# A change to a kernel

A Trainium2 kernel in Tile. Each change is traced through the code before it is run; then its result is given, and at the end why.

## The inputs

From the reference program:

~~~python
D_MODEL = 1024
BATCH = 1
SEQ = 512
DEPTH = 1
GRID_W = 64
CTX_LEN = 256
RET_W = D_MODEL // 2
RET_HEADS = 4
RET_HEAD_DIM = RET_W // RET_HEADS
RET_CHUNK = 128
ROPE_BASE = 10000.0
ROPE_FREQS = RET_HEAD_DIM // 4
FNET_W = D_MODEL // 4
FNET_GROUPS = 4
FNET_GROUP_DIM = FNET_W // FNET_GROUPS
GMLP_W = D_MODEL // 4
GMLP_GROUPS = 4
GMLP_GROUP_DIM = GMLP_W // GMLP_GROUPS
GMLP_CHUNK = 128
N_BRANCH = 3
D_FF = 4 * D_MODEL
EPS = 1e-6
IN_W = 4 * RET_W + FNET_W + 2 * GMLP_W + N_BRANCH * D_MODEL
IN_SPLITS = (RET_W, 2 * RET_W, 3 * RET_W, 4 * RET_W, 4 * RET_W + FNET_W,
             4 * RET_W + FNET_W + GMLP_W, 4 * RET_W + FNET_W + 2 * GMLP_W)
kernel_name = "hybrid_retention_fourier_sgu_prefix_dit"
_first_inputs = setup_inputs
_narrow_inputs = setup_inputs
~~~

The reference program's inputs, by name, type and shape:

~~~text
x: float32 [1, 512, 1024]
c: float32 [1, 1024]
ctx: float32 [1, 256, 1024]
c_ctx: float32 [1024]
w_mod: float32 [1, 1024, 6144]
b_mod: float32 [1, 6144]
g_pre_mix: float32 [1, 1024]
g_post_mix: float32 [1, 1024]
g_pre_mlp: float32 [1, 1024]
g_post_mlp: float32 [1, 1024]
w_in: float32 [1, 1024, 5888]
ret_decay_logit: float32 [1, 2, 4]
sgu_w_s: float32 [1, 4, 128, 128]
sgu_b_s: float32 [1, 4, 128]
sgu_norm: float32 [1, 256]
w_branch_a: float32 [1, 512, 1024]
w_branch_b: float32 [1, 256, 1024]
w_branch_c: float32 [1, 256, 1024]
w_out: float32 [1, 1024, 1024]
w_up: float32 [1, 1024, 4096]
w_down: float32 [1, 4096, 1024]
~~~

## The kernel

This version passes the check below. Parts that the changes do not touch are left out, as marked.

~~~python
from contextlib import ExitStack
import numpy as np
import concourse.bass as bass
import concourse.tile as tile
from concourse import mybir
from concourse._compat import with_exitstack
F32 = mybir.dt.float32
F32R = mybir.dt.float32r
BF16 = mybir.dt.bfloat16
F16 = mybir.dt.float16
AF = mybir.ActivationFunctionType
ALU = mybir.AluOpType
AX = mybir.AxisListType
P = 128
D = 1024
KT = D // P
L = 512
LC = 256
H = 4
HD = 128
EPS = 1e-6
@with_exitstack
def kernel_body(ctx: ExitStack, tc: tile.TileContext, i: dict, out: bass.AP):
    nc = tc.nc
    V, S, PE, G = nc.vector, nc.scalar, nc.tensor, nc.gpsimd
    const = ctx.enter_context(tc.tile_pool(name="const", bufs=1))
    slot_pool = ctx.enter_context(tc.tile_pool(name="slots", bufs=28))
    aux_pool = ctx.enter_context(tc.tile_pool(name="aux", bufs=9))
    raw_pool = ctx.enter_context(tc.tile_pool(name="raw", bufs=3))
    hi_pool = ctx.enter_context(tc.tile_pool(name="whi", bufs=3))
    lo_pool = ctx.enter_context(tc.tile_pool(name="wlo", bufs=3))
    work = ctx.enter_context(tc.tile_pool(name="work", bufs=5))
    small = ctx.enter_context(tc.tile_pool(name="small", bufs=1))
    psum = ctx.enter_context(tc.tile_pool(name="psum", bufs=8, space=bass.MemoryType.PSUM))
    def slot(shape, dt, name):
        return slot_pool.tile(shape, dt, name=name, tag="s")
    def aux(shape, dt, name):
        return aux_pool.tile(shape, dt, name=name, tag="a")
    def bank(name="ps"):
        return psum.tile([P, 512], F32, name=name, tag="ps")
    def tmp(name, n=512):
        return work.tile([P, n], F32, name=name, tag="t")
    def f32(ap):
        return ap.bitcast(F32)
    ctx.enter_context(tc.manual_schedule(engines={mybir.EngineType.PE, mybir.EngineType.SP}))
    plan = ([("kq", k) for k in range(KT)] + [("u", 0), ("u", 1), ("vs", 0), ("vs", 1), ("f", 0), ("f", 1)]
            + [("gate", 0)] + [("v", a) for a in range(4)] + [("gate", 1)] + [("dft_l", a) for a in range(4)] + [("gate", 2)]
            + [("v", a) for a in range(4, 8)] + [("k", a) for a in range(4)])
    for h in range(H):
        plan += [("g", h), ("gate", 3 + 2 * h), ("gate", 4 + 2 * h)]
    for n in range(11, 24):
        plan += [("gate", n)] + ([("out", n - 16)] if 16 <= n < 20 else [])
    plan += [("abc", m) for m in range(KT)] + [("out", m) for m in range(4, KT)]
    plan += [("upr", k) for k in range(KT)] + [("up", KT + m) for m in range(KT)]
    for q in range(1, 4):
        plan += [("down", KT * (q - 1) + m) for m in range(KT)]
        plan += [("up", KT * (q + 1) + m) for m in range(KT)] if q < 3 else []
    plan += [("down", 24 + m) for m in range(KT)]
    index = {key: n for n, key in enumerate(plan)}
    place = {("out", m): aux for m in range(4)}
    place[("out", 7)] = slot
    place.update({("upr", k): aux if 2 <= k <= 5 else slot for k in range(KT)})
    place.update({("down", 24 + m): slot for m in range(6)})
    source = {"kq": "w_kq", "u": "w_u", "vs": "w_vs", "f": "w_f", "gate": "w_gate", "v": "w_v", "dft_l": "dft_l",
              "k": "w_k", "g": "w_g", "out": "w_out", "abc": "w_abc", "upr": "w_up0", "up": "w_up", "down": "w_down"}
    ready = {}
    fetched = [0]
    latest = [None]
    def fetch(later=False):
        key = plan[fetched[0]]
        fetched[0] += 1
        where = place.get(key)
        size = 516 if key[0] == "dft_l" else 1024
        raw = raw_pool.tile([P, size], F32, name="raw", tag="raw")
        nc.sync.dma_start(out=raw, in_=i[source[key[0]]][{"v": key[1] % 4, "up": key[1] - KT}.get(key[0], key[1])])
        hi = where([P, 1024], F32R, "rhi") if where else hi_pool.tile([P, size], F32R, name="whi", tag="whi")
        with tc.high_priority(offset=30):
            S.activation(out=hi, in_=raw, func=AF.Copy)
        lo = where([P, 1024], F32R, "rlo") if where else lo_pool.tile([P, size], F32R, name="wlo", tag="wlo")
        ready[key] = (hi, lo)
        rest = lambda: V.tensor_tensor(out=lo, in0=raw, in1=f32(hi), op=ALU.subtract)
        if later:
            return rest
        with tc.high_priority(offset=30):
            return rest()
    def prefetch(kind, n):
        while fetched[0] <= index[kind, n]:
            fetch()
    def chunk(kind, n, ahead=2):
        key = (kind, n)
        while fetched[0] < min(len(plan), index[key] + 1 + ahead):
            fetch()
        return ready.pop(key)
    def split(dst_hi, dst_lo, src):
        S.activation(out=dst_hi, in_=src, func=AF.Copy)
        V.tensor_tensor(out=dst_lo, in0=src, in1=f32(dst_hi), op=ALU.subtract)
    def mm3(ps, w, x, first, last):
        PE.matmul(ps, w[0], x[0], start=first, stop=False)
        PE.matmul(ps, w[0], x[1], start=False, stop=False)
        latest[0] = PE.matmul(ps, w[1], x[0], start=False, stop=last)
    def hl(t, sl=slice(None)):
        return t[:, 0, sl], t[:, 1, sl]
    def product(ps, w, xs_, sl=slice(None)):
        for k in range(KT):
            ks = slice(128 * k, 128 * k + 128)
            mm3(ps, (w[0][:, ks], w[1][:, ks]), hl(xs_[k], sl), k == 0, k == KT - 1)
    xs, wmod1 = [], []
    def load_x(a):
        t = slot([P, 2, L], F32, "x")
        nc.sync.dma_start(out=t, in_=i["xT"][:, 2 * a:2 * a + 2, :])
        xs.append(t)
    def xk(k):
        return xs[k // 2][:, k % 2, :]
    def load_wmod1(k, j):
        if j == 1:
            wmod1.append({})
        wmod1[k][j] = slot([P, D], F32, "wmod1")
        nc.sync.dma_start(out=wmod1[k][j], in_=i["w_modT"][j, k])
    ones_r = const.tile([P, P], F32R, name="ones")
    G.memset(f32(ones_r), 1.0)
    ones = f32(ones_r)
    eps_c = const.tile([P, 1], F32, name="eps_c")
    G.memset(eps_c, EPS)
    eps_h = const.tile([P, 1], F32, name="eps_h")
    G.memset(eps_h, -0.5 * EPS)
    probe = const.tile([P, 1], F32, name="probe")
    prologue = tc.manual_schedule(engines={mybir.EngineType.DVE, mybir.EngineType.Activation, mybir.EngineType.Pool})
    prologue.__enter__()
    c8 = aux([8, 2 * P + KT], F32, "c8")
    nc.scalar.dma_start(out=c8, in_=i["c"])
    c8, sel = c8[:, 0:2 * P].rearrange("a (j p) -> a j p", j=2), c8[:, 2 * P:]
    vecs = const.tile([P, 10, KT], F32, name="vecs")
    nc.gpsimd.dma_start(out=vecs, in_=i["vecs"])
    xl = small.tile([P, 8], F32, name="xl")
    nc.gpsimd.dma_start(out=xl, in_=i["logit"])
    G_PRE, G_POST, G_PRE2, G_POST2 = range(6, 10)
    for a in range(4):
# ... lines 138 to 140 left out
    def keep_warm(n):
        ps = bank("warm")
        for _ in range(n):
            PE.matmul(ps, ones, ones.unsqueeze(1).broadcast_to([P, 4, P]), start=True, stop=True)
    s8 = aux([8, 2, P], F32, "s8")
    def silu8():
        S.activation(out=s8, in_=c8, func=AF.Sigmoid)
        V.tensor_tensor(out=s8, in0=s8, in1=c8, op=ALU.mult)
    def spread(j):
        pbs = [bank(), bank()]
        for k in range(KT):
            PE.matmul(pbs[k // 4][:, 128 * (k % 4):128 * (k % 4) + 128], sel[:, k:k + 1].broadcast_to([KT, P]), s8[:, j],
                      start=True, stop=True)
        return pbs
    def keep(dst, pbs, hhs=range(2)):
        for hh in hhs:
            S.copy(out=dst[:, 512 * hh:512 * hh + 512], in_=pbs[hh])
    def rstd(sums, n, size, r, between=None):
        step = size // len(sums)
        r0, w, a = tmp("r0", size), tmp("w", size), tmp("a", size)
        cuts = [slice(step * e, step * e + step) for e in range(len(sums))]
        for sl, ss in zip(cuts, sums):
            S.activation(out=r0[:, sl], in_=ss, func=AF.Abs_reciprocal_sqrt, scale=1.0 / n, bias=eps_c)
            if between:
                S.activation(out=w[:, sl], in_=ss, func=AF.Identity, scale=-0.5 / n, bias=eps_h)
            else:
                V.tensor_scalar(out=w[:, sl], in0=ss, scalar1=-0.5 / n, scalar2=-0.5 * EPS, op0=ALU.mult, op1=ALU.add)
        for sl in cuts:
            S.activation(out=a[:, sl], in_=r0[:, sl], func=AF.Square)
        if between:
            between()
        for sl in cuts:
            V.tensor_tensor(out=a[:, sl], in0=a[:, sl], in1=w[:, sl], op=ALU.mult)
        for sl in cuts:
            V.scalar_tensor_tensor(out=r[:, sl], in0=a[:, sl], scalar=1.5, in1=r0[:, sl], op0=ALU.add, op1=ALU.mult)
    cb = const.tile([P, D], F32, name="cb")
    mod = const.tile([P, 6, KT], F32, name="mod")
    modc = const.tile([P, 2, KT], F32, name="modc")
    gs1 = const.tile([P, KT], F32, name="gs1")
    gs1c = const.tile([P, KT], F32, name="gs1c")
    def matvec(wt, cvec, bias_col, dst_col, keep=False):
        prod = work.tile([P, D], BF16, name="prod", tag="t") if keep else wt
        return V.tensor_tensor_reduce(out=prod, in0=wt, in1=cvec, scale=1.0, scalar=bias_col,
                               op0=ALU.mult, op1=ALU.add, accum_out=dst_col)
    def scale_col(dst, sc, g):
        V.scalar_tensor_tensor(out=dst, in0=sc, scalar=1.0, in1=g, op0=ALU.add, op1=ALU.mult)
    def scaled(xr, x, gs, r):
        V.scalar_tensor_tensor(out=xr, in0=x, scalar=gs, in1=r, op0=ALU.mult, op1=ALU.mult)
    def shifted(hi, lo, xr, sh):
        S.activation(out=hi, in_=xr, func=AF.Identity, bias=sh)
        return lambda: V.scalar_tensor_tensor(out=lo, in0=xr, scalar=sh, in1=f32(hi), op0=ALU.add, op1=ALU.subtract)
    def matvec1(k, j):
        matvec(wmod1[k][j], cb, vecs[:, j, k:k + 1], mod[:, j, k:k + 1], keep=True)
        if j == 1:
            scale_col(gs1[:, k:k + 1], mod[:, 1, k:k + 1], vecs[:, G_PRE, k:k + 1])
    S.activation(out=probe, in_=eps_c, func=AF.Sigmoid)
    ssx = [bank("ssx")[:, 0:256] for _ in range(2)]
    def x_squares(a):
        sq = aux([P, 2, L], F32, "sq")
        if a < 3:
            S.activation(out=sq[:, 0], in_=xs[a][:, 0], func=AF.Square)
            V.tensor_tensor(out=sq[:, 1], in0=xs[a][:, 1], in1=xs[a][:, 1], op=ALU.mult)
        else:
            S.activation(out=sq, in_=xs[a], func=AF.Square)
        V.tensor_tensor(out=sq[:, 0], in0=sq[:, 0], in1=sq[:, 1], op=ALU.add)
        for e in range(2):
            PE.matmul(ssx[e], ones, sq[:, 0, 256 * e:256 * e + 256], start=a == 0, stop=a == 3)
    keep_warm(3)
    silu8()
    pbs = spread(0)
    x_squares(0)
    S.activation(out=probe, in_=eps_c, func=AF.Abs_reciprocal_sqrt)
# ... lines 213 to 216 left out
    matvec1(0, 1)
    rx = aux([P, L], F32, "rx")
    rstd(ssx, D, L, rx, lambda: matvec1(0, 0))
    ccb = aux([P, D], F32, "ccb")
    pbc = spread(1)
    keep_warm(3)
    hs = []
    def scale_x(k, parts=1):
        xr = tmp("xr")
        for e in range(parts):
            sl = slice(L // parts * e, L // parts * (e + 1))
            scaled(xr[:, sl], xk(k)[:, sl], gs1[:, k:k + 1], rx[:, sl])
        return xr
    def make_h(k, xr, parts=1):
        h = slot([P, 2, L], F32R, "h")
        hs.append(h)
        cuts = [slice(L // parts * e, L // parts * (e + 1)) for e in range(parts)]
        rests = [shifted(h[:, 0, sl], h[:, 1, sl], xr[:, sl], mod[:, 0, k:k + 1]) for sl in cuts]
        return lambda: [rest() for rest in rests]
    lg = const.tile([P, 8], F32, name="lg")
    lgn = const.tile([P, 8], F32, name="lgn")
    def log_sigmoid():
        ax, y, z, z2, pp = (small.tile([P, 8], F32, name=f"ls{n}", tag=f"v{n}") for n in range(5))
        G.tensor_scalar(out=ax, in0=xl, scalar1=-1.0, scalar2=None, op0=ALU.mult)
        V.tensor_tensor(out=ax, in0=ax, in1=xl, op=ALU.max)
        yield
        S.activation(out=y, in_=ax, func=AF.Exp, scale=-1.0)
        yield
        V.tensor_scalar(out=z, in0=y, scalar1=2.0, scalar2=None, op0=ALU.add)
        V.reciprocal(out=z, in_=z)
        G.tensor_tensor(out=z, in0=z, in1=y, op=ALU.mult)
        G.tensor_tensor(out=z2, in0=z, in1=z, op=ALU.mult)
        G.tensor_scalar(out=pp, in0=z2, scalar1=1.0 / 23.0, scalar2=None, op0=ALU.mult)
        for n in range(21, 1, -2):
            G.tensor_scalar(out=pp, in0=pp, scalar1=1.0 / n, scalar2=None, op0=ALU.add)
            G.tensor_tensor(out=pp, in0=pp, in1=z2, op=ALU.mult)
        G.tensor_scalar(out=pp, in0=pp, scalar1=1.0, scalar2=None, op0=ALU.add)
        G.tensor_tensor(out=pp, in0=pp, in1=z, op=ALU.mult)
        G.tensor_scalar(out=pp, in0=pp, scalar1=-2.0, scalar2=None, op0=ALU.mult)
        G.tensor_scalar(out=xl, in0=xl, scalar1=0.0, scalar2=None, op0=ALU.min)
        G.tensor_tensor(out=lg, in0=xl, in1=pp, op=ALU.add)
        G.tensor_scalar(out=lgn, in0=lg, scalar1=-1.0, scalar2=None, op0=ALU.mult)
# ... lines 259 to 263 left out
    xr = scale_x(0, 2)
# ... lines 265 to 300 left out
    def background(n=1):
        for _ in range(n):
            if bg:
                j, k = bg.pop(0)
                t = raw_pool.tile([P, D], F32, name="wmod2", tag="wmod2", bufs=2)
                load = nc.gpsimd.dma_start(out=t, in_=i["w_modT"][j, k])
                tc.add_manual_dep(load.ins, latest[0].ins.name,
                                  mybir.DependencyInfo(mybir.DependencyClass.Sync, mybir.DependencyReason.DATA))
                loaded.append((t, j, k))
            if len(loaded) > 1 or (loaded and not bg):
                t, j, k = loaded.pop(0)
                matvec(t, cb, vecs[:, j, k:k + 1], mod[:, j, k:k + 1])
    kq_rot = [None] * H
    def rope(n):
        if n < H:
            kq_rot[n] = slot([P, 2, L], F32, "kq")
        table, dst, ps = (tabk, tabq)[n // H], kq_rot[n % H][:, n // H], kq[n]
        b = tmp("rb")
        with tc.high_priority(offset=60):
            V.tensor_tensor(out=dst, in0=ps, in1=table[:, 0], op=ALU.mult)
        S.copy(out=b[0:64], in_=ps[64:128])
        S.copy(out=b[64:128], in_=ps[0:64])
        V.tensor_tensor(out=b, in0=b, in1=table[:, 1], op=ALU.mult)
        V.tensor_tensor(out=dst, in0=dst, in1=b, op=ALU.add)
    hcs, xcs = [], []
    def context_matvec(k):
        with tc.issue_after(last_split.ins):
            for j in range(2):
                matvec(wmod1[k][j], ccb, vecs[:, j, k:k + 1], modc[:, j, k:k + 1])
        scale_col(gs1c[:, k:k + 1], modc[:, 1, k:k + 1], vecs[:, G_PRE, k:k + 1])
    def context_load():
        for a in range(2):
            t = aux([P, 4, LC], F32, "xc")
            nc.sync.dma_start(out=t, in_=i["ctxT"][:, 4 * a:4 * a + 4, :])
            xcs.append(t)
        acc = tmp("sqc_sum").rearrange("p (a c) -> p a c", a=2)
        for a in range(2):
            sq = aux([P, 4, LC], F32, "sqc")
            S.activation(out=sq, in_=xcs[a], func=AF.Square)
            V.tensor_tensor(out=sq[:, 0:2], in0=sq[:, 0:2], in1=sq[:, 2:4], op=ALU.add)
            V.tensor_tensor(out=acc[:, a], in0=sq[:, 0], in1=sq[:, 1], op=ALU.add)
        return acc
    rc = aux([P, LC], F32, "rc")
    def context_rstd(acc):
        ssc = bank()
        for a in range(2):
            PE.matmul(ssc[:, 0:LC], ones, acc[:, a], start=a == 0, stop=a == 1)
        rstd([ssc[:, 0:LC]], D, LC, rc)
    def context_h(k):
        xr = tmp("xrc", LC)
        scaled(xr, xcs[k // 4][:, k % 4], gs1c[:, k:k + 1], rc)
        if k % 2 == 0:
            t = slot([P, 2, 2, LC], F32R, "hc")
            hcs.extend([t[:, 0], t[:, 1]])
        shifted(hcs[k][:, 0], hcs[k][:, 1], xr, modc[:, 0, k:k + 1])()
    ug = slot([P, 2, L], F32, "ug")
    def u_proj(j):
        ps = bank()
        product(ps, chunk("u", j), hs)
        S.activation(out=ug[:, j], in_=ps, func=AF.Gelu_apprx_tanh)
# ... lines 361 to 382 left out
    def f_proj(j):
        ps = bank()
        product(ps, chunk("f", j), hs)
        t = slot([P, 2, L], F32R, "fT")
        split(t[:, 0], t[:, 1], ps)
        fT.append(t)
    gsil = {}
    def g_proj(h):
        ps = bank()
        product(ps, chunk("g", h), hs)
        if h % 2 == 0:
            gsil[h // 2] = slot([P, 2, L], F32, "gsil")
        dst = gsil[h // 2][:, h % 2]
        S.activation(out=dst, in_=ps, func=AF.Sigmoid)
        V.tensor_tensor(out=dst, in0=dst, in1=ps, op=ALU.mult)
    gates = {}
    def gate(n):
        ps = bank()
        product(ps, chunk("gate", n), hs)
        if n % 2 == 0:
            gates[n] = slot([P, 2, L], F32, "gate")
        S.activation(out=gates[n - n % 2][:, n % 2], in_=ps, func=AF.Sigmoid)
    sguT = []
    gn = const.tile([P, 2], F32, name="gn")
    bsb = aux([P, 2, P], F32, "bsb")
    def sgu_prepare():
# ... lines 409 to 416 left out
        S.activation(out=sq, in_=vg3, func=AF.Square)
        ss, w, r0, a = (small.tile([P, 16], F32, name=f"sv{n}", tag=f"v{n}") for n in range(4))
        V.tensor_reduce(out=ss, in_=sq, axis=AX.X, op=ALU.add)
        V.tensor_scalar(out=w, in0=ss, scalar1=-0.5 / 64, scalar2=-0.5 * EPS, op0=ALU.mult, op1=ALU.add)
        S.activation(out=r0, in_=ss, func=AF.Abs_reciprocal_sqrt, scale=1.0 / 64, bias=eps_c)
        V.tensor_tensor(out=a, in0=r0, in1=r0, op=ALU.mult)
        V.tensor_tensor(out=a, in0=a, in1=w, op=ALU.mult)
        V.scalar_tensor_tensor(out=r0, in0=a, scalar=1.5, in1=r0, op0=ALU.add, op1=ALU.mult)
        V.tensor_tensor(out=vg3, in0=vg3, in1=r0.unsqueeze(2).broadcast_to([P, 16, 64]), op=ALU.mult)
# ... lines 426 to 451 left out
    def fourier_load():
        dc = tmp("dc")
        nc.sync.dma_start(out=dc, in_=i["dft_c"])
        split(dch[:, 0], dch[:, 1], dc)
# ... lines 456 to 476 left out
        S.copy(out=b, in_=pb)
# ... lines 478 to 489 left out
    v_tok = [slot([P, 2, 512], F32, "v") for _ in range(2)]
    def token_rows(kind, first, hh, pss, a):
        w = chunk(kind, first + a)
        for kk in range(2):
            k = 2 * a + kk
            sl = slice(512 * kk, 512 * kk + 512)
            for t, ps in enumerate(pss):
                mm3(ps, hl(hh[k], slice(128 * t, 128 * t + 128)), (w[0][:, sl], w[1][:, sl]), k == 0, k == KT - 1)
    posd = small.tile([P, 2, 2, 1], F32, name="posd")
    def context_weights():
        nc.sync.dma_start(out=posd.rearrange("p a b c -> p (a b c)"), in_=i["pos_state"])
        ws = small.tile([P, 2, 2, 4], F32, name="wstate")
        V.tensor_tensor(out=ws, in0=posd.broadcast_to([P, 2, 2, 4]),
                        in1=lg.rearrange("p (d h) -> p d h", d=2).unsqueeze(1).broadcast_to([P, 2, 2, 4]), op=ALU.mult)
        S.activation(out=ws, in_=ws, func=AF.Exp)
        V.tensor_scalar(out=ws, in0=ws, scalar1=float(HD) ** -0.5, scalar2=None, op0=ALU.mult)
        return ws
    def context_states(ws, pk, pc):
        vct = aux([P, 2, 512], F32, "vc")
        for t in range(2):
            S.copy(out=vct[:, t], in_=pc[t])
        kws = [aux([P, 2, 512], F32, "kw") for _ in range(2)]
        for d in range(2):
            for t in range(2):
                V.tensor_tensor(out=kws[d][:, t].rearrange("p (h e) -> p h e", h=4),
                                in0=pk[t].rearrange("p (h e) -> p h e", h=4),
                                in1=ws[:, t, d].unsqueeze(2).broadcast_to([P, 4, P]), op=ALU.mult)
        return kws, vct
    def context_products(kws, vct):
        st = [slot([P, 2, 512], F32R, "state") for _ in range(2)]
        for d in range(2):
            ps = bank()
            for h in range(4):
                hsl = slice(128 * h, 128 * h + 128)
                for t in range(2):
                    PE.matmul(ps[:, hsl], kws[d][:, t, hsl], vct[:, t, hsl], start=t == 0, stop=t == 1)
            split(st[d][:, 0], st[d][:, 1], ps)
        return st
# ... lines 528 to 530 left out
    def ret_prepare(h):
        e = aux([P, 896], F32, "strip")
        V.tensor_scalar(out=e, in0=dpos, scalar1=lgn[:, 4 + h:5 + h], scalar2=None, op0=ALU.mult)
        V.scalar_tensor_tensor(out=e, in0=dpos, scalar=lg[:, h:h + 1], in1=e, op0=ALU.mult, op1=ALU.min)
        S.activation(out=e, in_=e, func=AF.Exp)
        parts = []
        for j in range(2):
            t = aux([P, 2, L], F32R, f"kqs{j}")
            split(t[:, 0], t[:, 1], kq_rot[h][:, j])
            parts.append(t)
        return e, parts[0], parts[1]
# ... lines 542 to 555 left out
    def ret_scores(h, strip, kT, qT):
        pT = []
        for s in range(4):
            ps = bank()
            mm3(ps, hl(kT, slice(128 * s, 128 * s + 128)), hl(qT), True, True)
            t = aux([P, 2, 512], F32R, "pT")
            d = tmp("pd")
            V.tensor_tensor(out=d, in0=ps, in1=strip[:, 384 - 128 * s:896 - 128 * s], op=ALU.mult)
            split(t[:, 0], t[:, 1], d)
            pT.append(t)
        return pT
    def ret_out(h, qdec, vh, pT):
        po = bank()
        hsl = slice(128 * h, 128 * h + 128)
        for d in range(2):
            mm3(po, hl(state[d], hsl), hl(qdec[d]), d == 0, False)
        for s in range(4):
            mm3(po, (vh[:, 0, s], vh[:, 1, s]), hl(pT[s]), False, s == 3)
        sq = tmp("osq")
        S.activation(out=sq, in_=po, func=AF.Square)
        parts = [work.tile([P, L], F32R, name="osqr", tag="t") for _ in range(2)]
        split(parts[0], parts[1], sq)
        return po, parts
    def ret_norm(h, po, sq):
        ss = bank()
        for n in range(2):
            PE.matmul(ss, ones_r, sq[n], start=n == 0, stop=n == 1)
        r = tmp("ro")
        rstd([ss], HD, L, r)
        V.tensor_tensor(out=r, in0=r, in1=po, op=ALU.mult)
        V.tensor_tensor(out=r, in0=r, in1=gsil[h // 2][:, h % 2], op=ALU.mult)
        t = slot([P, 2, L], F32R, "retT")
        split(t[:, 0], t[:, 1], r)
        retT.append(t)
    rope(0)
    rope(1)
# ... lines 592 to 615 left out
    for k in range(4):
        context_h(k)
    px = [bank() for _ in range(4)]
    for a in range(4):
        token_rows("v", 0, hs, px, a)
        if a == 1:
            wsh, vn = sgu_prepare()
    for t in range(4):
        S.copy(out=v_tok[t // 2][:, t % 2], in_=px[t])
    ptk = fourier_channels()
    nc.sync.dma_start(out=pos, in_=i["pos"])
    for k in range(4, 8):
        context_h(k)
# ... lines 629 to 632 left out
    gate(2)
    pc = [bank() for _ in range(2)]
    pk = [bank() for _ in range(2)]
    for a in range(4):
        token_rows("v", 4, hcs, pc, a)
# ... lines 638 to 640 left out
    kws, vct = context_states(ws, pk, pc)
    prev = None
    for h in range(H):
        pts = ret_scores(h, *dec)
        if h == 0:
# ... lines 646 to 648 left out
            ops = ret_prepare_out(0)
        else:
            g_proj(h)
            ret_norm(h - 1, *prev)
            gate(3 + 2 * h)
        background()
        prev = ret_out(h, *ops, pts)
        if h + 1 < H:
            dec = ret_prepare(h + 1)
        gate(4 + 2 * h)
        background()
        if h + 1 < H:
            ops = ret_prepare_out(h + 1)
    gate(11)
    ret_norm(3, *prev)
    background()
    for n in range(12, 24):
        gate(n)
        background(2 if n < 16 else 1)
    while len(bg) > 7 or len(loaded) > 1:
        background()
    gg1 = const.tile([P, KT], F32, name="gg1")
    gs2 = const.tile([P, KT], F32, name="gs2")
    gg2 = const.tile([P, KT], F32, name="gg2")
    V.tensor_tensor(out=gg1, in0=mod[:, 2], in1=vecs[:, G_POST], op=ALU.mult)
    scale_col(gs2, mod[:, 4], vecs[:, G_PRE2])
    branch_in = retT + fourT + sguT
    merged = []
    for m in range(KT):
        w = chunk("abc", m)
        pss = [bank() for _ in range(3)]
        for k in (4, 5, 6, 7, 0, 1, 2, 3):
            b = 0 if k < 4 else (1 if k < 6 else 2)
            sl = slice(128 * k, 128 * k + 128)
            mm3(pss[b], (w[0][:, sl], w[1][:, sl]), hl(branch_in[k]), k in (0, 4, 6), k in (3, 5, 7))
        acc = []
        for b in (1, 2, 0):
            n = 8 * b + m
            t = tmp(f"mg{b}")
            V.tensor_tensor(out=t, in0=pss[b], in1=gates[n - n % 2][:, n % 2], op=ALU.mult)
            acc.append(t)
            if b != 1:
                V.tensor_tensor(out=acc[0], in0=acc[0], in1=t, op=ALU.add)
        t = slot([P, 2, L], F32R, "merged")
        split(t[:, 0], t[:, 1], acc[0])
        merged.append(t)
    HT = L // 2
    halves = [slice(0, HT), slice(HT, L)]
    def add_squares(acc, src, first):
        if first:
            S.activation(out=acc, in_=src, func=AF.Square)
        else:
            q = work.tile([P, 2, HT], F32, name="sqh", tag="t")
            with tc.high_priority(offset=150):
                S.activation(out=q, in_=src, func=AF.Square)
                V.tensor_tensor(out=acc, in0=acc, in1=q, op=ALU.add)
    def total(acc):
        ps = bank()
        with tc.high_priority(offset=150):
            V.tensor_tensor(out=acc[:, 0], in0=acc[:, 0], in1=acc[:, 1], op=ALU.add)
        PE.matmul(ps[:, 0:HT], ones, acc[:, 0], start=True, stop=True)
        return ps[:, 0:HT]
    def over(r, n):
        return r.unsqueeze(1).broadcast_to([P, n, HT])
    xs.clear()
    for a in range(4):
        load_x(a)
    wo = {}
    ys = {}
    sums = [aux([P, 2, 2, HT], F32, "sums") for _ in range(2)]
    h2 = [slot([P, 2, L], F32R, "h2") for _ in range(KT)]
    def out_proj(half, m):
        if half == 0:
            wo[m] = chunk("out", m)
        if m % 4 == 0:
            ys[half, m // 4] = slot([P, 4, HT], F32, "y")
        ps = bank()
        product(ps[:, 0:HT], wo[m], merged, halves[half])
        y = ys[half, m // 4]
        S.activation(out=y[:, m % 4], in_=ps[:, 0:HT], func=AF.Copy)
        if m % 2 == 1:
            add_squares(sums[half][:, 0], y[:, m % 4 - 1:m % 4 + 1], m == 1)
            for n in (m - 1, m):
                S.activation(out=y[:, n % 4], in_=y[:, n % 4], func=AF.Copy, scale=gg1[:, n:n + 1])
    def mix_residual(half):
        r = tmp("ry", HT)
        rstd([total(sums[half][:, 0])], D, HT, r)
        for a in range(4):
            y = ys[half, a // 2]
            x = xs[a][:, :, halves[half]]
            if a % 2 == 0:
                V.tensor_tensor(out=y, in0=y, in1=over(r, 4), op=ALU.mult)
            V.tensor_tensor(out=x, in0=x, in1=y[:, 2 * (a % 2):2 * (a % 2) + 2], op=ALU.add)
            add_squares(sums[half][:, 1], x, a == 0)
    def mlp_input(half):
        r = tmp("rx2", HT)
        rstd([total(sums[half][:, 1])], D, HT, r)
        for m in range(KT):
            if m % 2 == 0:
                pair = work.tile([P, 2, HT], F32, name="xr2", tag="t")
            xr = pair[:, m % 2]
            scaled(xr, xk(m)[:, halves[half]], gs2[:, m:m + 1], r)
            last_lo[0] = shifted(h2[m][:, 0, halves[half]], h2[m][:, 1, halves[half]], xr, mod[:, 3, m:m + 1])()
    hidden = {}
    def activate(n, sl, ps):
        r = tmp("relu", sl.stop - sl.start)
        S.activation(out=r, in_=ps, func=AF.Relu)
        S.activation(out=r, in_=r, func=AF.Square)
        split(hidden[n][:, 0, sl], hidden[n][:, 1, sl], r)
    def up(q, m):
        n = KT * q + m
        w = chunk("up", n)
        hidden[n] = (aux if q % 2 else slot)([P, 2, L], F32R, "a2")
        ps = bank()
        product(ps, w, h2)
        activate(n, slice(0, L), ps)
    last_lo = [None]
    wu = []
    pus = {}
    def up_first(half, k):
        if half == 0:
            wu.append(chunk("upr", k, min(3, 7 - k)))
        if k == 0:
            pus[half] = [bank("pu") for _ in range(4)]
        w = wu[k]
        x = hl(h2[k], halves[half])
        parts = ((0, 0), (1, 0), (0, 1))
        for m, (a, b) in ([(m, p) for p in parts for m in range(KT)] if k == 0 else
                          [(m, p) for m in range(KT) for p in parts]):
            ps = pus[half][m // 2][:, HT * (m % 2):HT * (m % 2) + HT]
            latest[0] = PE.matmul(ps, w[a][:, 128 * m:128 * m + 128], x[b],
                                  start=k == 0 and (a, b) == parts[0] and m % 2 == 0,
                                  stop=k == KT - 1 and (a, b) == parts[2], skip_group_check=True)
    def up_first_done(half):
        for m in range(KT):
            if half == 0:
                hidden[m] = slot([P, 2, L], F32R, "a2")
            activate(m, halves[half], pus[half][m // 2][:, HT * (m % 2):HT * (m % 2) + HT])
    for m in range(KT):
        out_proj(0, m)
    out_proj(1, 0)
    mix_residual(0)
    for m in range(1, 6):
        out_proj(1, m)
        prefetch("upr", min(m, 4))
    mlp_input(0)
    for m in range(6, 8):
        out_proj(1, m)
    up_first(0, 0)
    up_first(0, 1)
    mix_residual(1)
    for k in range(2, 7):
        up_first(0, k)
    mlp_input(1)
    up_first(0, 7)
    up_first_done(0)
    for k in range(KT):
        up_first(1, k)
        with tc.issue_after(last_lo[0].ins):
            prefetch("up", KT + min(k // 2, 2))
    up_first_done(1)
    y2 = [slot([P, 2, L], F32, "y2") for _ in range(4)]
    def yk(m):
        return y2[m // 2][:, m % 2]
    def down(q, m):
        ps = bank()
        product(ps, chunk("down", KT * q + m), [hidden[KT * q + k] for k in range(KT)])
        if q == 0:
            S.copy(out=yk(m), in_=ps)
        else:
            V.tensor_tensor(out=yk(m), in0=yk(m), in1=ps, op=ALU.add)
    for m in range(KT):
        up(1, m)
        background()
    V.tensor_tensor(out=gg2, in0=mod[:, 5], in1=vecs[:, G_POST2], op=ALU.mult)
    for q in range(1, 4):
        for m in range(KT):
            down(q - 1, m)
        if q < 3:
            for m in range(KT):
                up(q + 1, m)
    wd = {}
    last_squares = []
    sums2 = aux([P, 2, 2, HT], F32, "sums2")
    def last_down(half, m):
        if half == 0:
            wd[m] = chunk("down", 24 + m)
        ps = bank()
        product(ps[:, 0:HT], wd[m], [hidden[24 + k] for k in range(KT)], halves[half])
        y = yk(m)[:, halves[half]]
        V.tensor_tensor(out=y, in0=y, in1=ps[:, 0:HT], op=ALU.add)
        if half == 1 and m >= 6:
            q = tmp("sql", HT)
            S.activation(out=q, in_=y, func=AF.Square)
            last_squares.append(q)
            S.activation(out=y, in_=y, func=AF.Copy, scale=gg2[:, m:m + 1])
        elif m % 2 == 1:
            y = y2[m // 2]
            add_squares(sums2[:, half], y[:, :, halves[half]], m == 1)
            for e in range(2):
                S.activation(out=y[:, e, halves[half]], in_=y[:, e, halves[half]], func=AF.Copy,
                             scale=gg2[:, m - 1 + e:m + e])
    def finish(half, ss):
        r = tmp("ry2", HT)
        rstd([ss], D, HT, r)
        for a in range(4):
            y, x = y2[a][:, :, halves[half]], xs[a][:, :, halves[half]]
            V.tensor_tensor(out=y, in0=y, in1=over(r, 2), op=ALU.mult)
            (G if half == 1 and a % 2 == 0 else V).tensor_tensor(out=x, in0=x, in1=y, op=ALU.add)
            nc.sync.dma_start(out=out[:, 2 * a:2 * a + 2, halves[half]], in_=x)
    for m in range(KT):
        last_down(0, m)
    last_down(1, 0)
    finish(0, total(sums2[:, 0]))
    for m in range(1, 7):
        last_down(1, m)
    ss = bank()[:, 0:HT]
    V.tensor_tensor(out=sums2[:, 1, 0], in0=sums2[:, 1, 0], in1=sums2[:, 1, 1], op=ALU.add)
    V.tensor_tensor(out=sums2[:, 1, 0], in0=sums2[:, 1, 0], in1=last_squares[0], op=ALU.add)
    last_down(1, 7)
    PE.matmul(ss, ones, sums2[:, 1, 0], start=True, stop=False)
    PE.matmul(ss, ones, last_squares[1], start=False, stop=True)
    finish(1, ss)
def _tiles(w):
    kt, m = w.shape[0] // P, w.shape[1] // P
    return np.ascontiguousarray(w.reshape(kt, P, m, P).transpose(2, 1, 0, 3)).reshape(m, P, kt * P)
def _rows(w, per):
    kt, m = w.shape[0] // P, w.shape[1]
    return np.ascontiguousarray(w.reshape(kt // per, per, P, m).transpose(0, 2, 1, 3)).reshape(kt // per, P, per * m)
def _constants():
    f8 = np.float64
    t = np.arange(L)
    freqs = (10000.0 ** (-np.arange(32, dtype=f8) / 32)).astype(np.float32)
    ang = np.concatenate([(t // 64).astype(np.float32)[None] * freqs[:, None],
                          (t % 64).astype(np.float32)[None] * freqs[:, None]], axis=0).astype(f8)
    cos, sin = np.cos(ang), np.sin(ang)
    base = np.stack([np.concatenate([cos, cos]), np.concatenate([-sin, sin])], axis=1)
    rope = np.stack([base * HD ** -0.5, base], axis=1).astype(np.float32)
    b = 2 * np.pi * (np.outer(np.arange(64), np.arange(33)) % 64) / 64
    dft_c = np.zeros((2, P, 2, P))
    for g in range(4):
        row, col = slice(64 * (g % 2), 64 * (g % 2) + 64), slice(4 + 31 * g, 35 + 31 * g)
        dft_c[g // 2, row, 0, g], dft_c[g // 2, row, 1, g] = np.cos(b[:, 0]), np.cos(b[:, 32])
        dft_c[g // 2, row, 0, col], dft_c[g // 2, row, 1, col] = np.cos(b[:, 1:32]), np.sin(b[:, 1:32])
    dft_c = dft_c.transpose(1, 0, 2, 3).reshape(P, 512)
    al = 2 * np.pi * (np.outer(t, np.arange(258)) % L) / L
    sc = 1.0 / np.sqrt(L * 64.0)
    dft_l = np.concatenate([np.cos(al) * sc, np.sin(al) * sc], axis=1).reshape(4, P, 516)
    p = np.arange(P)[:, None]
    pos = np.concatenate([np.arange(896)[None] - 384 - p, np.broadcast_to(np.concatenate([t + 1, L - t]), (P, 2 * L))], axis=1)
    s = p + 128 * np.arange(2)[None]
    pos_state = np.stack([LC - 1 - s, s], axis=2).reshape(P, 4)
    out = dict(rope=rope, dft_c=dft_c, dft_l=dft_l, pos_state=pos_state)
    out = {k: np.ascontiguousarray(v, dtype=np.float32) for k, v in out.items()}
    out["pos"] = pos.astype(np.float16)
    return out
def _fourier_rows(w):
    g, c = np.arange(4)[:, None], np.arange(1, 32)[None]
    return w[np.concatenate([64 * np.arange(4), (64 * g + c).ravel(), 64 * np.arange(4) + 32, (64 * g + 64 - c).ravel()])]
def _layout(a):
    def cols(v):
        return v.reshape(-1, KT, P).transpose(2, 0, 1)
# ... lines 911 to 913 left out
    arr = {
        "c": np.concatenate([a["c"].reshape(8, P), a["c_ctx"].reshape(8, P), np.eye(8, dtype=np.float32)], axis=1),
        "logit": np.broadcast_to(a["ret_decay_logit"].reshape(1, 8), (P, 8)),
        "xT": a["x"][0].T.reshape(KT, P, L).transpose(1, 0, 2),
        "ctxT": a["ctx"][0].T.reshape(KT, P, LC).transpose(1, 0, 2),
        "vecs": np.concatenate([cols(a["b_mod"][0])] + [cols(a[n][0]) for n in
                               ("g_pre_mix", "g_post_mix", "g_pre_mlp", "g_post_mlp")], axis=1),
        "g_norm": a["sgu_norm"][0].reshape(2, P).T,
        "w_modT": a["w_mod"][0].T.reshape(6, KT, P, D),
        "w_kq": _rows(np.concatenate([k, q], axis=1), 1),
        "w_v": _rows(v, 2),
        "w_k": _rows(k, 2),
        "w_vs": _rows(vs, 4),
        "w_g": _tiles(g), "w_f": _tiles(f), "w_u": _tiles(u), "w_gate": _tiles(gt),
        "w_sT": a["sgu_w_s"][0].transpose(2, 0, 1).reshape(P, 4 * P),
        "b_s": np.repeat(a["sgu_b_s"][0].reshape(2, 2, P).transpose(1, 0, 2), 64, axis=0),
        "w_abc": _tiles(np.concatenate([a["w_branch_a"][0], _fourier_rows(a["w_branch_b"][0]), a["w_branch_c"][0]], axis=0)),
        "w_out": _tiles(a["w_out"][0]),
        "w_up0": _rows(a["w_up"][0][:, :D], 1),
        "w_up": _tiles(a["w_up"][0][:, D:]),
        "w_down": np.concatenate([_tiles(a["w_down"][0][D * n:D * n + D]) for n in range(4)]),
    }
    arr.update(_constants())
    return {n: np.ascontiguousarray(v) for n, v in arr.items()}
def kernel(**inputs):
    import concourse.bacc as _bacc
    from concourse.bass_utils import run_bass_kernel_spmd as _run
    arr = _layout({n: np.asarray(v) for n, v in inputs.items()})
    nc = _bacc.Bacc("TRN2", target_bir_lowering=False, num_devices=1)
    aps = {n: nc.dram_tensor(f"in_{n}", v.shape, mybir.dt.from_np(v.dtype), kind="ExternalInput").ap()
           for n, v in arr.items()}
    out = nc.dram_tensor("out_y", (P, KT, L), F32, kind="ExternalOutput").ap()
    with tile.TileContext(nc) as tc:
        kernel_body(tc, aps, out)
    r = _run(nc, [{f"in_{n}": v for n, v in arr.items()}], core_ids=[0])
# ... lines 949 to 951 left out
~~~

## The check

Each version is built for the chip and then run in the instruction-level simulator with its race detector on. The run must end, and the outputs must be finite and agree with the reference within bounds. A version can fail by a data race, a semaphore race, a deadlock, NaN or inf, wrong values, a read of memory that it has not written, or a refusal by the build. The simulator fills memory that was never written with NaN and refuses most reads of bytes that still belong to an earlier tile. Tile gives a tile its slot at its first write; tiles of one tag take their slots in the order in which the code first writes them, while other ready work may be reordered; a deadlock over slots is found when the kernel is built.

## Change 1, to the kernel above

~~~diff
--- before.py
+++ after.py
@@ -51,18 +51,13 @@
     for n in range(11, 24):
         plan += [("gate", n)] + ([("out", n - 16)] if 16 <= n < 20 else [])
     plan += [("abc", m) for m in range(KT)] + [("out", m) for m in range(4, KT)]
-    plan += [("upr", k) for k in range(KT)] + [("up", KT + m) for m in range(KT)]
-    for q in range(1, 4):
-        plan += [("down", KT * (q - 1) + m) for m in range(KT)]
-        plan += [("up", KT * (q + 1) + m) for m in range(KT)] if q < 3 else []
-    plan += [("down", 24 + m) for m in range(KT)]
+    plan += [("upa", u) for u in range(KT)] + [("down", m) for m in range(4 * KT)]
     index = {key: n for n, key in enumerate(plan)}
     place = {("out", m): aux for m in range(4)}
     place[("out", 7)] = slot
-    place.update({("upr", k): aux if 2 <= k <= 5 else slot for k in range(KT)})
     place.update({("down", 24 + m): slot for m in range(6)})
     source = {"kq": "w_kq", "u": "w_u", "vs": "w_vs", "f": "w_f", "gate": "w_gate", "v": "w_v", "dft_l": "dft_l",
-              "k": "w_k", "g": "w_g", "out": "w_out", "abc": "w_abc", "upr": "w_up0", "up": "w_up", "down": "w_down"}
+              "k": "w_k", "g": "w_g", "out": "w_out", "abc": "w_abc", "upa": "w_up", "down": "w_down"}
     ready = {}
     fetched = [0]
     latest = [None]
@@ -72,7 +67,7 @@
         where = place.get(key)
         size = 516 if key[0] == "dft_l" else 1024
         raw = raw_pool.tile([P, size], F32, name="raw", tag="raw")
-        nc.sync.dma_start(out=raw, in_=i[source[key[0]]][{"v": key[1] % 4, "up": key[1] - KT}.get(key[0], key[1])])
+        nc.sync.dma_start(out=raw, in_=i[source[key[0]]][{"v": key[1] % 4, "upa": 2 * key[1]}.get(key[0], key[1])])
         hi = where([P, 1024], F32R, "rhi") if where else hi_pool.tile([P, size], F32R, name="whi", tag="whi")
         with tc.high_priority(offset=30):
             S.activation(out=hi, in_=raw, func=AF.Copy)
@@ -103,7 +98,9 @@
     def product(ps, w, xs_, sl=slice(None)):
         for k in range(KT):
             ks = slice(128 * k, 128 * k + 128)
-            mm3(ps, (w[0][:, ks], w[1][:, ks]), hl(xs_[k], sl), k == 0, k == KT - 1)
+            x = xs_[k]
+            x = (x[0][:, sl], x[1][:, sl]) if isinstance(x, tuple) else hl(x, sl)
+            mm3(ps, (w[0][:, ks], w[1][:, ks]), x, k == 0, k == KT - 1)
     xs, wmod1 = [], []
     def load_x(a):
         t = slot([P, 2, L], F32, "x")
@@ -716,7 +713,6 @@
     wo = {}
     ys = {}
     sums = [aux([P, 2, 2, HT], F32, "sums") for _ in range(2)]
-    h2 = [slot([P, 2, L], F32R, "h2") for _ in range(KT)]
     def out_proj(half, m):
         if half == 0:
             wo[m] = chunk("out", m)
@@ -740,93 +736,192 @@
                 V.tensor_tensor(out=y, in0=y, in1=over(r, 4), op=ALU.mult)
             V.tensor_tensor(out=x, in0=x, in1=y[:, 2 * (a % 2):2 * (a % 2) + 2], op=ALU.add)
             add_squares(sums[half][:, 1], x, a == 0)
+    full, parts = {}, {}
+    def in_parts(name, src, where):
+        hi, lo = where([P, 4, HT], F32R, "bhi"), where([P, 4, HT], F32R, "blo")
+        S.activation(out=hi, in_=src, func=AF.Copy)
+        V.tensor_tensor(out=lo, in0=src, in1=f32(hi), op=ALU.subtract)
+        parts[name] = (hi, lo)
     def mlp_input(half):
         r = tmp("rx2", HT)
         rstd([total(sums[half][:, 1])], D, HT, r)
-        for m in range(KT):
-            if m % 2 == 0:
-                pair = work.tile([P, 2, HT], F32, name="xr2", tag="t")
-            xr = pair[:, m % 2]
-            scaled(xr, xk(m)[:, halves[half]], gs2[:, m:m + 1], r)
-            last_lo[0] = shifted(h2[m][:, 0, halves[half]], h2[m][:, 1, halves[half]], xr, mod[:, 3, m:m + 1])()
-    hidden = {}
-    def activate(n, sl, ps):
-        r = tmp("relu", sl.stop - sl.start)
-        S.activation(out=r, in_=ps, func=AF.Relu)
-        S.activation(out=r, in_=r, func=AF.Square)
-        split(hidden[n][:, 0, sl], hidden[n][:, 1, sl], r)
-    def up(q, m):
-        n = KT * q + m
-        w = chunk("up", n)
-        hidden[n] = (aux if q % 2 else slot)([P, 2, L], F32R, "a2")
-        ps = bank()
-        product(ps, w, h2)
-        activate(n, slice(0, L), ps)
-    last_lo = [None]
-    wu = []
-    pus = {}
-    def up_first(half, k):
-        if half == 0:
-            wu.append(chunk("upr", k, min(3, 7 - k)))
-        if k == 0:
-            pus[half] = [bank("pu") for _ in range(4)]
-        w = wu[k]
-        x = hl(h2[k], halves[half])
-        parts = ((0, 0), (1, 0), (0, 1))
-        for m, (a, b) in ([(m, p) for p in parts for m in range(KT)] if k == 0 else
-                          [(m, p) for m in range(KT) for p in parts]):
-            ps = pus[half][m // 2][:, HT * (m % 2):HT * (m % 2) + HT]
-            latest[0] = PE.matmul(ps, w[a][:, 128 * m:128 * m + 128], x[b],
-                                  start=k == 0 and (a, b) == parts[0] and m % 2 == 0,
-                                  stop=k == KT - 1 and (a, b) == parts[2], skip_group_check=True)
-    def up_first_done(half):
-        for m in range(KT):
+        for j in range(2):
+            b = full[j, half] = slot([P, 4, HT], F32, "h2")
+            for m in range(4 * j, 4 * j + 4):
+                if m % 2 == 0:
+                    pair = work.tile([P, 2, HT], F32, name="xr2", tag="t")
+                xr = pair[:, m % 2]
+                scaled(xr, xk(m)[:, halves[half]], gs2[:, m:m + 1], r)
+                S.activation(out=b[:, m % 4], in_=xr, func=AF.Identity, bias=mod[:, 3, m:m + 1])
             if half == 0:
-                hidden[m] = slot([P, 2, L], F32R, "a2")
-            activate(m, halves[half], pus[half][m // 2][:, HT * (m % 2):HT * (m % 2) + HT])
+                in_parts(("B11", "B21")[j], b, slot)
+    def mlp_sums():
+        b11, b12, b21, b22 = full[0, 0], full[0, 1], full[1, 0], full[1, 1]
+        n2 = slot([P, 4, HT], F32, "n2")
+        V.tensor_tensor(out=b11, in0=b11, in1=b12, op=ALU.subtract)
+        V.scalar_tensor_tensor(out=n2, in0=b11, scalar=-1.0, in1=b22, op0=ALU.mult, op1=ALU.subtract)
+        in_parts("T2", n2, aux)
+        V.tensor_tensor(out=b12, in0=b22, in1=b12, op=ALU.subtract)
+        in_parts("T3", b12, aux)
+        in_parts("T1", b11, aux)
+        V.scalar_tensor_tensor(out=b21, in0=n2, scalar=-1.0, in1=b21, op0=ALU.mult, op1=ALU.subtract)
+        in_parts("T4", b21, aux)
+        in_parts("B22", b22, slot)
+    NU = 16
+    raw_hidden, hidden = {}, {}
+    weights = {}
+    def unit_weights(u):
+        w1, w2 = i["w_up"][2 * u], i["w_up"][2 * u + 1]
+        lower, upper = slice(0, 512), slice(512, 1024)
+        r1 = raw_pool.tile([P, D], F32, name="r1", tag="raw")
+        nc.sync.dma_start(out=r1, in_=w1)
+        r2 = raw_pool.tile([P, D], F32, name="r2", tag="raw")
+        nc.sync.dma_start(out=r2, in_=w2)
+        yield
+        if (u, "a") not in weights:
+            a = hi_pool.tile([P, D], F32R, name="whi", tag="whi"), lo_pool.tile([P, D], F32R, name="wlo", tag="wlo")
+            with tc.high_priority(offset=30):
+                split(*a, r1)
+            weights[u, "a"] = a
+        nc.gpsimd.dma_start(out=r2[:, lower], in_=w2[:, upper], accum_op=ALU.add)
+        yield
+        x = raw_pool.tile([P, 512], F32, name="s2", tag="wmod2", bufs=2)
+        with tc.high_priority(offset=30):
+            V.tensor_tensor(out=x, in0=r2[:, lower], in1=r1[:, lower], op=ALU.add)
+        nc.gpsimd.dma_start(out=r1[:, lower], in_=w2[:, lower], accum_op=ALU.add)
+        yield
+        b = hi_pool.tile([P, D], F32R, name="whi", tag="whi"), lo_pool.tile([P, D], F32R, name="wlo", tag="wlo")
+        with tc.high_priority(offset=30):
+            split(b[0][:, lower], b[1][:, lower], x)
+            split(b[0][:, upper], b[1][:, upper], r1[:, lower])
+        weights[u, "b"] = b
+        nc.gpsimd.dma_start(out=x, in_=w1[:, upper], accum_op=ALU.add)
+        yield
+        c = hi_pool.tile([P, D], F32R, name="whi", tag="whi"), lo_pool.tile([P, D], F32R, name="wlo", tag="wlo")
+        with tc.high_priority(offset=30):
+            split(*c, r2)
+        weights[u, "c"] = c
+        yield
+        d = hi_pool.tile([P, D], F32R, name="whi", tag="whi"), lo_pool.tile([P, D], F32R, name="wlo", tag="wlo")
+        with tc.high_priority(offset=30):
+            split(d[0][:, lower], d[1][:, lower], x)
+        weights[u, "d"] = d
+        yield
+    steps_of = {}
+    def prepare(u, n):
+        if u >= NU:
+            return
+        if u not in steps_of:
+            steps_of[u] = [unit_weights(u), 0]
+        while steps_of[u][1] < n:
+            next(steps_of[u][0])
+            steps_of[u][1] += 1
+    def seventh(ps, u, w, upper, x, first=False):
+        hi, lo = weights[u, w]
+        for k in range(4):
+            ks = slice(512 * upper + 128 * k, 512 * upper + 128 * k + 128)
+            for n, (a, b) in enumerate(((hi, 0), (hi, 1), (lo, 0))):
+                latest[0] = PE.matmul(ps, a[:, ks], parts[x][b][:, k], start=first and k == 0 and n == 0,
+                                      stop=k == 3 and n == 2, skip_group_check=True)
+    chain = {}
+    urgent = dict(offset=100)
+    N1, N2 = halves
+    def unit_first(u):
+        if u not in chain:
+            chain[u] = bank("chain")[:, 0:HT]
+        t = raw_hidden[u] = slot([P, 2, L], F32, "ru")
+        seventh(chain[u], u, "a", 0, "B11", True)
+        with tc.high_priority(**urgent):
+            S.copy(out=t[:, 0, N1], in_=chain[u])
+        p2 = bank()[:, 0:HT]
+        seventh(p2, u, "a", 1, "B21", True)
+        with tc.high_priority(**urgent):
+            V.tensor_tensor(out=t[:, 0, N1], in0=t[:, 0, N1], in1=p2, op=ALU.add)
+    def unit_rest(u):
+        t, ch = raw_hidden[u], chain[u]
+        side = bank()[:, 0:HT]
+        prepare(u + 1, 1)
+        seventh(ch, u, "b", 0, "T2")
+        with tc.high_priority(**urgent):
+            S.activation(out=t[:, 1, N1], in_=ch, func=AF.Copy, scale=-1.0)
+        seventh(side, u, "b", 1, "T3", True)
+        with tc.high_priority(**urgent):
+            S.activation(out=t[:, 1, N2], in_=side, func=AF.Copy, scale=-1.0)
+        prepare(u + 1, 3)
+        seventh(ch, u, "c", 0, "T1")
+        with tc.high_priority(**urgent):
+            V.tensor_tensor(out=t[:, 1, N2], in0=t[:, 1, N2], in1=ch, op=ALU.subtract)
+        seventh(side, u, "c", 1, "T4")
+        with tc.high_priority(**urgent):
+            V.tensor_tensor(out=t[:, 1, N1], in0=t[:, 1, N1], in1=side, op=ALU.subtract)
+        prepare(u + 1, 5)
+        seventh(ch, u, "d", 0, "B22")
+        with tc.high_priority(**urgent):
+            S.copy(out=t[:, 0, N2], in_=ch)
+        prepare(u + 1, 6)
+        V.scalar_tensor_tensor(out=t, in0=t, scalar=0.0, in1=t, op0=ALU.max, op1=ALU.mult)
+    def split_hidden(u):
+        t = raw_hidden.pop(u)
+        hi, lo = slot([P, 2, L], F32R, "ahi"), slot([P, 2, L], F32R, "alo")
+        split(hi, lo, t)
+        for e in range(2):
+            hidden[2 * u + e] = (hi[:, e], lo[:, e])
     for m in range(KT):
         out_proj(0, m)
     out_proj(1, 0)
     mix_residual(0)
     for m in range(1, 6):
         out_proj(1, m)
-        prefetch("upr", min(m, 4))
     mlp_input(0)
     for m in range(6, 8):
         out_proj(1, m)
-    up_first(0, 0)
-    up_first(0, 1)
+    def early(pair):
+        ps = bank("chain")
+        for u in (2 * pair, 2 * pair + 1):
+            weights[u, "a"] = chunk("upa", u, min(2, 7 - u))
+            chain[u] = ps[:, halves[u % 2]]
+            t = raw_hidden[u] = slot([P, 2, L], F32, "ru")
+            seventh(chain[u], u, "a", 0, "B11", u % 2 == 0)
+        for u in (2 * pair, 2 * pair + 1):
+            p2 = bank()[:, 0:HT]
+            seventh(p2, u, "a", 1, "B21", True)
+            t = raw_hidden[u][:, 0, N1]
+            S.copy(out=t, in_=chain[u])
+            V.tensor_tensor(out=t, in0=t, in1=p2, op=ALU.add)
+    early(0)
     mix_residual(1)
-    for k in range(2, 7):
-        up_first(0, k)
+    early(1)
     mlp_input(1)
-    up_first(0, 7)
-    up_first_done(0)
-    for k in range(KT):
-        up_first(1, k)
-        with tc.issue_after(last_lo[0].ins):
-            prefetch("up", KT + min(k // 2, 2))
-    up_first_done(1)
+    early(2)
+    early(3)
+    mlp_sums()
+    prepare(0, 6)
+    for u in range(KT):
+        unit_rest(u)
+        if u < 4:
+            split_hidden(u)
+        background()
     y2 = [slot([P, 2, L], F32, "y2") for _ in range(4)]
     def yk(m):
         return y2[m // 2][:, m % 2]
     def down(q, m):
         ps = bank()
-        product(ps, chunk("down", KT * q + m), [hidden[KT * q + k] for k in range(KT)])
+        product(ps, chunk("down", KT * q + m, min(2, 7 - m)), [hidden[KT * q + k] for k in range(KT)])
         if q == 0:
             S.copy(out=yk(m), in_=ps)
         else:
             V.tensor_tensor(out=yk(m), in0=yk(m), in1=ps, op=ALU.add)
-    for m in range(KT):
-        up(1, m)
-        background()
     V.tensor_tensor(out=gg2, in0=mod[:, 5], in1=vecs[:, G_POST2], op=ALU.mult)
-    for q in range(1, 4):
+    for q in range(3):
         for m in range(KT):
-            down(q - 1, m)
-        if q < 3:
-            for m in range(KT):
-                up(q + 1, m)
+            down(q, m)
+            if q < 2 and m >= 4:
+                prepare(8 + 4 * q, m - 3)
+        for u in range(4 * q + 4, 4 * q + 8):
+            split_hidden(u)
+            if q < 2:
+                unit_first(u + 4)
+                unit_rest(u + 4)
     wd = {}
     last_squares = []
     sums2 = aux([P, 2, 2, HT], F32, "sums2")
@@ -929,8 +1024,7 @@
         "b_s": np.repeat(a["sgu_b_s"][0].reshape(2, 2, P).transpose(1, 0, 2), 64, axis=0),
         "w_abc": _tiles(np.concatenate([a["w_branch_a"][0], _fourier_rows(a["w_branch_b"][0]), a["w_branch_c"][0]], axis=0)),
         "w_out": _tiles(a["w_out"][0]),
-        "w_up0": _rows(a["w_up"][0][:, :D], 1),
-        "w_up": _tiles(a["w_up"][0][:, D:]),
+        "w_up": _tiles(a["w_up"][0]),
         "w_down": np.concatenate([_tiles(a["w_down"][0][D * n:D * n + D]) for n in range(4)]),
     }
     arr.update(_constants())
~~~

### Trace

1. Hunks in order.
- Plan: `upr`/`up` keys give way to `("upa", u)` for 8 units, then `("down", m)` for 32. The `upr` placement is dropped.
- `fetch`: index `2 * key[1]` for `upa`.
- `product`: accepts (hi, lo) tuples.
- The `h2` list is removed.
- Main hunk: `in_parts`, `mlp_input` and `mlp_sums` use tags "s" and "a". `unit_weights` uses raw (3), `wmod2` (2), whi (3), wlo (3) and accumulating DMAs on the Pool queue. It also adds `prepare`, `seventh`, `unit_first`, `unit_rest`, `split_hidden`, `early`, and a new driver loop around `down`.
- `_layout`: `w_up` is tiled whole. Part of `_layout` is left out, but the printed entry `"w_up": _tiles(a["w_up"][0])` is enough here.

2. Algebra. `_tiles` puts K tiles 0..3 in columns 0:512. Let w1 = (A11|A12), w2 = -(A21|A22). `r2[:, lower]` becomes -S1, where S1 = A21+A22. `x` = A11 - S1 = -S2. `r1[:, lower]` becomes A11 - A21 = S3. The last accumulate makes `x` = A12 - S2 = S4. On the activation side `b11` = -T1, `n2` = -T2, `b12` = T3, and `b21` = T2 - B21 = T4. The chain is P1, then +(-S2)(-T2) = P6, then +(-S1)(-T1) = P5, then +S4·B22 = P3. `t[:, 0, N2]` is therefore C12. `t[:, 1]` stores the negated values with `scale=-1.0` and `ALU.subtract`, which undoes the sign of w2. A suspected sign error in `x = r2 + r1` closes on those lines.

3. Are PSUM bits cleared between the two chains of one bank? In `early`, `seventh(chain[u], u, "a", 0, "B11", u % 2 == 0)` sets start only for the even unit. The Trainium skill's PSUM page says a first matmul clears the whole bank on its quadrants, and one without the flag overwrites where the bit is clear. The odd unit uses columns 256:512, so its first write overwrites. Later `seventh(ch, ...)` calls use `first=False` and add. `side` has its own bank with one start. Closed.

4. Accumulating DMAs: `nc.gpsimd.dma_start(out=r2[:, lower], in_=w2[:, upper], accum_op=ALU.add)` follows the SP load of `r2`. The Trainium skill's DMA page assigns accumulate to the Pool queue and requires a wait on earlier accesses of the same bytes. `r2` is a Tile tile written by both, so the dependence is tracked. `x += w1` comes after `split(b[0][:, lower], b[1][:, lower], x)` has read it, also through the tile. `r1[:, lower]` is altered after `a` and `x` read it. The source slices and destinations are all [P, 512] F32.

5. `wmod2`, 2 slots: at most one weight tile is pending in `loaded` when `x` of unit u+1 is first written. `prepare(u + 1, 6)` ends that `x` before the `background()` that brings the next load. Two slots suffice.

6. whi in `early`, 3 slots. For pair 0, chunks 0 and 1 with two ahead fetch units 0..3. Unit 3's hi waits for unit 0's second matmul group. PE's order there is P1(0), P1(1), P2(0), P2(1), and none of these needs unit 3. For u = 6 and 7 the ahead count is 1 and 0, so no `down` weight is fetched yet. No cycle.

7. whi in the first loop. `prepare(0, 6)` writes b0, c0, d0 into the three slots; `a` is skipped because `(0, "a")` exists. In `unit_rest(0)`, b1 takes b0's slot, c1 takes c0's, d1 takes d0's. Each release is a PE group already issued earlier. A middle trip, u = 4, repeats this: b5, c5, d5.

8. Last trip, u = 7. `unit_rest(7)` calls `prepare(u + 1, 1)` up to `prepare(u + 1, 6)` with u + 1 = 8. The guard is only `if u >= NU: return` with `NU = 16`, so unit 8 is prepared in full. `early` filled "a" only for units 0..7, so `if (u, "a") not in weights` is true and an extra tile a8 is made. First writes: a8 takes b7's slot, b8 takes c7's, c8 takes d7's. d8 must take a8's slot.

9. When is a8 released? Its last readers are the two `seventh(..., u, "a", ...)` groups in `unit_first(8)`. That call stands in `for u in range(4 * q + 4, 4 * q + 8)` with q = 0, u = 4, after `for m in range(KT): down(q, m)`. b8 and c8 are read in `unit_rest(8)`, later still.

10. Do the `down` products need whi? `chunk("down", 0, 2)` fetches keys down 0..2. `place` covers only `("down", 24 + m)` for m < 6, so these use `hi_pool.tile(... tag="whi")`. No earlier call fetched them: step 6 shows the `upa` chunks stop at key 7. All three slots hold a8, b8, c8, and d8 is also ahead of down 0 in the tag's write order.

11. Could PE run `unit_first(8)` first? `tc.manual_schedule(engines={mybir.EngineType.PE, mybir.EngineType.SP})` is entered for the whole body, so PE follows the code: `down(0, 0..7)` before `unit_first(8)`. The cycle is: `down(0, 0)` waits for its hi tile; that tile waits for a whi slot behind d8; d8 waits for a8's release; a8's release waits for `unit_first(8)`; and that waits behind `down(0, 0)` on PE. The lo tiles repeat it in `wlo`.

12. Does `prepare(8 + 4 * q, m - 3)` avert it? It would spread steps 1..4 over m = 4..7, but `steps_of[8][1]` is already 6, so its while loop does nothing. For q = 1, `unit_rest(11)` likewise prepares unit 12 early. A missing-key worry for `weights[8, "c"]` closes on the same fact: step 8 has already created it.

13. Remaining places. `d` is written only in its lower half and read only with `upper` = 0. Hidden tuples 2u and 2u+1 match `product`'s new branch. In the main slots, near the first `down`, xs 4, B parts 6, unfinished units 4, hidden 8 and `y2` 4 give 26 of 28, so no obvious excess arises before the whi cycle.

14. Forecast: the arithmetic and the PSUM use hold, but the 3-slot weight pools should be full of unit 8's weights when the first `down` needs one. That is fixed by program order on PE, not by timing, and a slot deadlock is reported when the kernel is built, ahead of any simulated access. The expected failure is a deadlock.

Verdict before the run: it deadlocks (chance of passing: 4 in 100).

### Result

The version deadlocked.

~~~text
DeadlockException: Deadlock detected!
Tile whi_4980 (needed by I-4982, InstActivation from kernel.py::90) is waiting for a slot of tag 'whi' (without tag= or offset=, a tile's tag is its name) of pool 'whi' (bufs=3); all of that tag's slots are held by whi_4922, whi_4956, whi_4963.
Tile raw_5036 (needed by I-5037, InstDMACopy from kernel.py::70) is waiting for a slot of tag 'raw' (without tag= or offset=, a tile's tag is its name) of pool 'raw' (bufs=3); all of that tag's slots are held by raw_4992, raw_4998, raw_5004.
If the tiles on a line above must be live at the same time, raise bufs= for their tag or give some of them another tag.
  line 1040, in kernel: with tile.TileContext(nc) as tc:
~~~

## Trying a fix

Steps 8 to 12 found this: `whi_4980` is d8, and `whi_4922`, `whi_4956`, `whi_4963` are a8, b8, c8; `raw_5036` queues behind the stalled `down` chunks. In this fix units 7 and 11 prepare nothing ahead, and steps 5 and 6 then get a caller after `unit_first`.

~~~diff
--- before.py
+++ after.py
@@ -840,6 +840,8 @@
     def unit_rest(u):
         t, ch = raw_hidden[u], chain[u]
+        prepare(u, 6)
+        following = NU if u in (7, 11) else u + 1
         side = bank()[:, 0:HT]
-        prepare(u + 1, 1)
+        prepare(following, 1)
         seventh(ch, u, "b", 0, "T2")
         with tc.high_priority(**urgent):
@@ -848,5 +850,5 @@
         with tc.high_priority(**urgent):
             S.activation(out=t[:, 1, N2], in_=side, func=AF.Copy, scale=-1.0)
-        prepare(u + 1, 3)
+        prepare(following, 3)
         seventh(ch, u, "c", 0, "T1")
         with tc.high_priority(**urgent):
@@ -855,9 +857,9 @@
         with tc.high_priority(**urgent):
             V.tensor_tensor(out=t[:, 1, N1], in0=t[:, 1, N1], in1=side, op=ALU.subtract)
-        prepare(u + 1, 5)
+        prepare(following, 5)
         seventh(ch, u, "d", 0, "B22")
         with tc.high_priority(**urgent):
             S.copy(out=t[:, 0, N2], in_=ch)
-        prepare(u + 1, 6)
+        prepare(following, 6)
         V.scalar_tensor_tensor(out=t, in0=t, scalar=0.0, in1=t, op0=ALU.max, op1=ALU.mult)
     def split_hidden(u):
~~~

While `down` runs, only a8 and b8 enter whi, in slots that down 5 and 6 release. c8 then takes down 7's slot and d8 takes a8's, after `unit_first(8)`; units 12 and 13 repeat it. r1, r2 and the last `down` raw fill three raw slots. The main slots reach 28 of 28 with the resident last weights, so no slack remains. The accumulating DMAs are still unproven in the simulator. Chance of passing: 77 in 100.

The patched version passed the check.

The run confirms that the build completes and the values agree; the patched version was not run on a chip. It cures the fault at both boundaries, units 8 and 12. Given up is the preparation of those units beside units 7 and 11, and c and d now stand behind `unit_first` in the code. "Units 12 and 13 repeat it" is false: only unit 12 does; `unit_rest(12)` prepares unit 13. The repair at unit 12 was not run alone.

## Why change 1 failed

The deciding rule comes from the check's text and the code: tiles of one tag are first written in code order, and PE under `manual_schedule` keeps code order too. A tile queued ahead of a phase's weights therefore must not need a slot whose last reader stands behind that phase on PE.

Before the change, the `up` and `down` weights were all fetched in the order of `plan`, by `chunk` or by `prefetch`, and that was also the order of their first use on PE.

The trace in hindsight. Step 11 decided it, resting on steps 8 to 10. The message confirms three held `whi` slots and a fourth tile, written by an activation outside `fetch`, waiting for one of them.

The `raw` line, not forecast, is a consequence. Step 11's claim that the lo tiles repeat the cycle in `wlo` is not shown by the message.

Step 12 also named the second place, `unit_rest(11)` preparing unit 12 before `down(1, 0)`; the patched version stops that as well.

The failing build gave no program to run, so it settled none of the doubts on arithmetic, PSUM and accumulating DMAs in steps 2 to 4. The patched version's pass supports those steps within the simulator. It also shows that the main slots, which the forecast counted to 28 of 28, suffice.

To carry over. When weights are prepared one unit ahead across a phase boundary, list the first writes of each shared tag in code order and check that no tile queued before the next phase's tiles needs a slot whose last reader stands behind that phase on a manually ordered engine.
